# A change to a kernel

A Trainium2 kernel in Tile. Each change is traced through the code before it is run; then its result is given, and at the end why.

## The inputs

From the reference program:

~~~python
D_MODEL = 1024
BATCH = 1
SEQ = 2048
DEPTH = 2
DEC_BATCH = 8
DEC_SEQ = 4
PAST_LEN = 4096
PAGE_SIZE = 128
N_MIXERS = 2
N_ATTN_LAYERS = (DEPTH + N_MIXERS - 1) // N_MIXERS
N_RWKV_LAYERS = DEPTH // N_MIXERS
N_META = 16
RMS_EPS = 1e-6
A_HEADS = 16
A_KV_HEADS = 4
A_GROUP = A_HEADS // A_KV_HEADS
A_HEAD_DIM = 64
A_WIDTH = A_HEADS * A_HEAD_DIM
A_KV_WIDTH = A_KV_HEADS * A_HEAD_DIM
WINDOW = 128
BLOCK = 128
N_BUCKETS = 32
MAX_DISTANCE = 128
R_HEAD_DIM = 64
R_HEADS = D_MODEL // R_HEAD_DIM
R_WIDTH = R_HEADS * R_HEAD_DIM
DECAY_LORA = 64
ICLR_LORA = 64
GN_EPS = 64e-5
N_SHIFT_MIX = 6
kernel_name = "hybrid_swa_sink_rwkv7_step"
_drawn_inputs = setup_inputs
def setup_inputs(seed: int = 0) -> dict:
    key = jax.random.key(seed)
    ks = jax.random.split(key, 32)
    nrm = jax.random.normal
    f32 = jnp.float32
    NA, NR = N_ATTN_LAYERS, N_RWKV_LAYERS
    return {
        "x_prompt": nrm(ks[0], (BATCH, SEQ, D_MODEL), f32),
        "x_sample": nrm(ks[1], (DEC_BATCH, DEC_SEQ, D_MODEL), f32),
        "cache_win_k": nrm(ks[2], (NA, DEC_BATCH, min(WINDOW, PAST_LEN), A_KV_HEADS, A_HEAD_DIM), f32),
        "cache_win_v": nrm(ks[3], (NA, DEC_BATCH, min(WINDOW, PAST_LEN), A_KV_HEADS, A_HEAD_DIM), f32),
        "state_wkv": 0.3 * nrm(ks[4], (NR, DEC_BATCH, R_HEADS, R_HEAD_DIM, R_HEAD_DIM), f32),
        "state_shift": nrm(ks[5], (NR, DEC_BATCH, D_MODEL), f32),
        "meta_tokens": nrm(ks[6], (N_META, D_MODEL), f32),
        "rel_bias_table": 0.5 * nrm(ks[7], (N_BUCKETS, A_HEADS), f32),
        "norm_gain": 1.0 + 0.05 * nrm(ks[8], (DEPTH, D_MODEL), f32),
        "final_gain": 1.0 + 0.05 * nrm(ks[9], (D_MODEL,), f32),
        "attn_w_in": nrm(ks[10], (NA, D_MODEL, 2 * A_WIDTH + 2 * A_KV_WIDTH), f32) * D_MODEL ** -0.5,
        "attn_sinks": 0.5 * nrm(ks[11], (NA, A_HEADS), f32),
        "attn_w_out": nrm(ks[12], (NA, A_WIDTH, D_MODEL), f32) * A_WIDTH ** -0.5,
        "rwkv_mu": jax.random.uniform(ks[13], (NR, N_SHIFT_MIX, D_MODEL), f32),
        "rwkv_w_in": nrm(ks[14], (NR, 4, D_MODEL, R_WIDTH), f32) * D_MODEL ** -0.5,
        "rwkv_w0": -1.0 + 0.5 * nrm(ks[15], (NR, R_WIDTH), f32),
        "rwkv_w1": nrm(ks[16], (NR, D_MODEL, DECAY_LORA), f32) * D_MODEL ** -0.5,
        "rwkv_w2": 0.5 * nrm(ks[17], (NR, DECAY_LORA, R_WIDTH), f32) * DECAY_LORA ** -0.5,
        "rwkv_a0": 0.5 * nrm(ks[18], (NR, R_WIDTH), f32),
        "rwkv_a1": nrm(ks[19], (NR, D_MODEL, ICLR_LORA), f32) * D_MODEL ** -0.5,
        "rwkv_a2": 0.5 * nrm(ks[20], (NR, ICLR_LORA, R_WIDTH), f32) * ICLR_LORA ** -0.5,
        "rwkv_k_k": 0.85 + 0.05 * nrm(ks[21], (NR, R_WIDTH), f32),
        "rwkv_k_a": 1.0 + 0.05 * nrm(ks[22], (NR, R_WIDTH), f32),
        "rwkv_r_k": 0.1 * nrm(ks[23], (NR, R_HEADS, R_HEAD_DIM), f32),
        "rwkv_ln_gamma": 1.0 + 0.05 * nrm(ks[24], (NR, R_WIDTH), f32),
        "rwkv_ln_beta": 0.02 * nrm(ks[25], (NR, R_WIDTH), f32),
        "rwkv_w_out": nrm(ks[26], (NR, R_WIDTH, D_MODEL), f32) * R_WIDTH ** -0.5,
    }
def setup_inputs(seed=0):
    import zlib
    import numpy as np
    out = dict(_drawn_inputs(seed))
    spreads = {}
    factors = {'attn_sinks': 8.0, 'rwkv_k_k': 4.482, 'rwkv_ln_gamma': 2.707, 'rwkv_ln_beta': 6.633}
    for name, (base, spread) in spreads.items():
        noise = np.random.default_rng([zlib.crc32(name.encode()), seed]).standard_normal(out[name].shape)
        drawn = base * np.exp(spread * noise) if base else spread * noise
        out[name] = __import__('jax').numpy.asarray(drawn.astype(out[name].dtype))
    for name, factor in factors.items():
        out[name] = (out[name] * factor).astype(out[name].dtype)
    return out
~~~

## The kernel

This version passes the check below. Parts that the changes do not touch are left out, as marked.

~~~python
import math
from contextlib import ExitStack
import numpy as np
import concourse.bass as bass
import concourse.tile as tile
from concourse import mybir
from concourse._compat import with_exitstack
F32 = mybir.dt.float32
F16 = mybir.dt.float16
I32 = mybir.dt.int32
AF = mybir.ActivationFunctionType
ALU = mybir.AluOpType
AX = mybir.AxisListType
PSUM = bass.MemoryType.PSUM
DRAM = bass.MemoryType.DRAM
P = 128
D = 1024
KC = 8
NB = 8
NT_S = 4
WSC = 64.0
# ... lines 22 to 24 left out
def tile_hybrid_step(ctx: ExitStack, tc: tile.TileContext, a, o, c):
    nc = tc.nc
    v_, s_, g_, t_ = nc.vector, nc.scalar, nc.gpsimd, nc.tensor
    seq = a["x_prompt"].shape[1]
    NT = seq // P
    def mm(out, lhsT, rhs, start, stop, **kw):
        t_.matmul(out=out, lhsT=lhsT, rhs=rhs, start=start, stop=stop, **kw)
    def act(out, in_, func=AF.Identity, **kw):
        s_.activation(out=out, in_=in_, func=func, **kw)
    def tt(e, out, in0, in1, op):
        e.tensor_tensor(out=out, in0=in0, in1=in1, op=op)
    def stt(out, in0, scalar, in1, op0, op1):
        v_.scalar_tensor_tensor(out=out, in0=in0, scalar=scalar, in1=in1, op0=op0, op1=op1)
    def dma(out, in_):
        nc.sync.dma_start(out=out, in_=in_)
    cst = ctx.enter_context(tc.tile_pool(name="cst", bufs=1))
    dram = ctx.enter_context(tc.tile_pool(name="dram", bufs=1, space=DRAM))
    dramr = ctx.enter_context(tc.tile_pool(name="dramr", bufs=3, space=DRAM))
    ident = cst.tile([P, P], F32, name="ident")
# ... lines 44 to 57 left out
    def scratch(name, shape, dt=F32):
        return [dram.tile(shape(t), dt, name=f"{name}_{t}") for t in range(NT + 1)]
# ... lines 60 to 72 left out
        g_.tensor_scalar(out=ms[:n], in0=ssq[:n], scalar1=1.0 / D, scalar2=1e-6, op0=ALU.mult, op1=ALU.add)
# ... lines 74 to 76 left out
    def split(hi, lo, src, **kw):
        act(hi, src, **kw)
        tt(v_, lo, src, hi, ALU.subtract)
    def dense_ws(ps, w, x):
        for kc in range(KC):
# ... lines 82 to 84 left out
    def dense_xs(ps, w, x):
        for kc in range(KC):
            mm(ps, x(kc, 0), w(kc, 0), kc == 0, False)
            mm(ps, x(kc, 1), w(kc, 0), False, False)
            mm(ps, x(kc, 0), w(kc, 1), False, kc == KC - 1)
    def load_block(wpool, stg, tag, pieces, shape, name, gain=None, wtag=None, late=False, **kw):
        st = stg.tile([P] + shape, F32, name="wst", tag=tag, **kw)
        for dst, src in pieces:
            dma(dst(st), src)
        w = wpool.tile([P, shape[0], 2, shape[1]], F16, name=name, tag=wtag or name)
        if gain is not None:
            stt(st, st, WSC, gain.broadcast_to([P] + shape), ALU.mult, ALU.mult)
            split(w[:, :, 0, :], w[:, :, 1, :], st)
        else:
            act(w[:, :, 0, :], st, scale=WSC)
            if not late:
                stt(w[:, :, 1, :], st, WSC, w[:, :, 0, :], ALU.mult, ALU.subtract)
            else:
                act(st, st, scale=WSC)
# ... lines 104 to 109 stand in the diff
        res = []
        for u in range(2):
            i = 2 * kp + u
            h = 8 * (i // 4) + (i % 4)
# ... lines 114 to 119 left out
    ws = wsx.enter_context(tc.tile_pool(name="ws", bufs=1, reuse_waits="tile"))
    with ExitStack() as ph:
        cs = ph.enter_context(tc.tile_pool(name="c0", bufs=1))
        wk = ph.enter_context(tc.tile_pool(name="wk0", bufs=1))
        pd = ph.enter_context(tc.tile_pool(name="pd0", bufs=2, space=PSUM))
        pa = ph.enter_context(tc.tile_pool(name="pa0", bufs=1, space=PSUM))
        big = ph.enter_context(tc.tile_pool(name="big0", bufs=4))
# ... lines 127 to 149 left out
                    ps = pd.tile([P, 4, n], F32, name="pd", tag="pd")
# ... lines 151 to 165 left out
        w_g = [load_block(ws, big, "big", pair_cols(1536, i), [KC, P], f"wg{i}", gain0, f"ws{12 + i}") for i in range(8)]
# ... lines 167 to 170 left out
        fps = pd.tile([P, 512], F32, name="pd", tag="pd")
# ... lines 172 to 183 left out
            bps = pd.tile([P, 4, P], F32, name="pd", tag="pd")
# ... lines 185 to 188 left out
        v_.tensor_scalar(out=sinks, in0=sinks, scalar1=8.0, scalar2=None, op0=ALU.mult)
# ... lines 190 to 202 left out
            kp = wk.tile([P, 2, 2, nb], F16, name="kp", tag="kp", bufs=3)
            ps = pd.tile([P, 2, nb], F32, name="pd", tag="pd")
# ... lines 205 to 212 left out
                ps = pd.tile([P, 512], F32, name="pd", tag="pd")
# ... lines 214 to 222 left out
                ps = pd.tile([P, len(gs), nb], F32, name="pd", tag="pd")
# ... lines 224 to 232 left out
                ps = pd.tile([P, len(gs), nb], F32, name="pd", tag="pd")
# ... lines 234 to 247 left out
            es = wk.tile([P, 16], F32, name="es", bufs=3)
# ... lines 249 to 258 left out
            yp = wk.tile([P, 2, KC, n], F16, name="yp", tag="yp", bufs=1)
# ... lines 260 to 287 left out
                    pp = wk.tile([P, 4, P], F32, name="pp", tag="pp", bufs=2)
# ... lines 289 to 315 left out
        def sample_attend(y0):
# ... lines 317 to 368 left out
            for b in range(NB):
# ... lines 370 to 377 left out
                for kv in range(4):
                    hs, gi = slice((kv % 2) * 64, (kv % 2) * 64 + 64), kv // 2
# ... lines 380 to 385 left out
        nblk = len(blocks)
        prev = None
        late = min(2, nblk - 1)
        for b in range(nblk):
            kf, kp, vts, qp, qf_, gT = project(b, xb)
            if b + 1 < nblk:
                xb = prep(b + 1)
            else:
                w_o = [load_block(ws, big, "big", out_rows(kp, ch), [2, 512], f"wo{ch}{kp}", None, f"ws{ch * 4 + kp}", late=True) for ch in range(2) for kp in range(4)]
                w_r = [load_block(ws, big, "big", [(whole, rw[0][:, :, i * P:(i + 1) * P])], [KC, P], f"wr{i}", None,
                                  f"ws{8 + i}", late=True) for i in range(8)]
            if b == 0:
# ... lines 398 to 405 left out
                g_.memset(kprev, 0.0)
                v_.tensor_copy(out=kprev[:, :, :, 112:128], in_=kp[:, :, :, 16:32])
                vprev = smp.tile([P, 256], F32, name="vprev0")
                g_.memset(vprev, 0.0)
# ... lines 410 to 415 stand in the diff
                off = place[t][1]
                attend(t, kp, off, kprev, poff, vts[t], vprev, qp, gT, off)
                kprev, poff, vprev = kp, off, vts[t]
            if b == late:
# ... lines 420 to 426 left out
        v_.tensor_copy(out=kt_o.rearrange("p (i c) -> p i c", i=2), in_=ktm[:, 0:2, :])
# ... lines 428 to 430 left out
    with ExitStack() as ph:
        wp = ph.enter_context(tc.tile_pool(name="w1", bufs=1, reuse_waits="tile"))
        cs = ph.enter_context(tc.tile_pool(name="c1", bufs=1, reuse_waits="tile"))
        wk = ph.enter_context(tc.tile_pool(name="wk1", bufs=1, reuse_waits="tile"))
        big = ph.enter_context(tc.tile_pool(name="big1", bufs=4, reuse_waits="tile"))
        pd = ph.enter_context(tc.tile_pool(name="pd1", bufs=5, space=PSUM, reuse_waits="tile"))
        pm = ph.enter_context(tc.tile_pool(name="pm1", bufs=2, space=PSUM, reuse_waits="tile"))
        pl = ph.enter_context(tc.tile_pool(name="pl1", bufs=1, space=PSUM, reuse_waits="tile"))
        st_ = {"xlast": None}
        def stage1(b):
# ... lines 441 to 444 left out
            for t in blocks[b]:
                n, off = ntok(t), place[t][1]
                yp = wk.tile([P, 2, KC, n], F16, name="yp", tag="yp", bufs=2)
# ... lines 448 to 456 left out
                    ps = pd.tile([P, 512], F32, name="pd", tag="pd")
# ... lines 458 to 530 left out
        nblk = len(blocks)
# ... lines 532 to 565 left out
                ps = pd.tile([P, len(gs), nb], F32, name="pd", tag="pd")
# ... lines 567 to 579 left out
        for b in range(nblk):
# ... lines 581 to 591 left out
            for t in blocks[b]:
                n, off = ntok(t), place[t][1]
                res = big.tile([P, 2, 8, 64], F32, name="resv", tag="big")
                for ch in range(2):
                    ps = pd.tile([P, 512], F32, name="pd", tag="pd")
                    dense_xs(ps[:n], lambda kc, part: w_vv[ch * 4 + kc // 2][:, kc % 2, part, :],
                             lambda kc, part: prv[kc // 4][:, (kc // 2) % 2, part, kc % 2, off:off + n])
                    act(res[:n, :, 4 * ch:4 * ch + 4, :], ps[:n].rearrange("p (g e d) -> p e g d", e=2, d=64), scale=1.0 / WSC)
                dma(v_d[t].rearrange("n e x -> n (e x)"), res[:n].rearrange("p e g d -> p (e g d)"))
# ... lines 601 to 634 stand in the diff
        k_b = cs.tile([P, KC, 1], F32, name="k_b")
        v_.tensor_scalar(out=k_b, in0=k_a, scalar1=-0.5, scalar2=1.0, op0=ALU.mult, op1=ALU.add)
        k_h = cs.tile([P, KC, 1], F32, name="k_h")
        v_.tensor_scalar(out=k_h, in0=k_a, scalar1=0.5, scalar2=None, op0=ALU.mult)
# ... lines 639 to 651 left out
        v_.tensor_copy(out=smk_a, in_=smk_s[:, 0:32])
# ... lines 653 to 659 left out
        rst0 = cs.tile([P, 4 * 32], F16, name="rst0")
        dma(rst0, c["reset0"])
        l2s = []
        for i in range(2):
# ... lines 664 to 694 stand in the diff
        def begin(idx, t, off, n, kind):
            u = Unit()
            u.idx, u.t, u.off, u.n, u.kind = idx, t, off, n, kind
            u.nch = n // 32
            u.np = (u.nch + 1) // 2
            u.cols = slice(off, off + n)
            u.hn, u.hb, u.Z, u.LS = [], [], [], [None, None]
            return u
        def head_sums(u, selt, x, hs):
# ... lines 704 to 728 stand in the diff
            for q in range(2):
                ps = pz.tile([P, 4, n], F32, name="pz", tag="pz")
                for j in range(4):
                    gc = slice((half * 4 + j) * P, (half * 4 + j + 1) * P)
                    mm(ps[:, j, :], w2h[:, q, gc], u.l1[:, q, :], True, False)
                    mm(ps[:, j, :], w2l[:, q, gc], u.l2[:, q, :n], False, True)
                act(Pt if q == 0 else c32(aa), c32(ps), AF.Tanh, scale=0.5 / WSC)
            v_.tensor_scalar(out=Pt, in0=Pt, scalar1=DECAY, scalar2=DECAY, op0=ALU.mult, op1=ALU.add)
# ... lines 737 to 747 stand in the diff
                                   in_=lw[:, gr, 0, :].rearrange("p (b t) -> p b t", t=4)[:, :, 0:3])
                Pp = pp
                v_.tensor_copy(out=u.pe[:, hs], in_=lw[:, :, 0, 3:32:4])
# ... lines 751 to 764 stand in the diff
                gr = half * 4 + j
                act(aa[:, j, :], aa[:, j, :], scale=k_h[:, gr, :], bias=k_b[:, gr, :])
# ... lines 767 to 776 stand in the diff
            kh, BK = u.k, u.BK[half]
            tt(v_, kh, u.aa, kh, ALU.mult)
            tt(v_, BK[:, :, :nch, 32:64], c32(kh), c32(u.ip), ALU.mult)
            mk = smk_s if u.kind == "s" else smk
            for c2 in range(u.np):
                w = min(2, nch - 2 * c2)
# ... lines 783 to 802 stand in the diff
            n, nch = u.n, u.nch
# ... lines 804 to 810 stand in the diff
            for q in range(4):
                dma(u.ln_d[q].rearrange("c g i -> g c i"), nsq[4 * q:4 * q + 4, :n].rearrange("g (c i) -> g c i", i=32))
            if u.kind != "m":
                bps = pz.tile([P, 512], F32, name="pz", tag="pz")
# ... lines 815 to 818 left out
        def inverse(u):
            nch = u.nch
            nl = nch * 16
            la_d = dramr.tile([2, nl // 2, 32, 32], F32, name="la_d", tag=f"la_d{nch}")
            tt_d = dramr.tile([32, 4, 4 * nch * 32], F32, name="tt_d", tag=f"tt_d{nch}")
# ... lines 824 to 830 stand in the diff
                g_.memset(ln, 1.0)
# ... lines 832 to 855 stand in the diff
                decay(u, half)
                yield
                scores(u, half)
                if half == 0:
                    yield
            norms(u)
            inverse(u)
            yield
        Zcount = [0]
        def new_Z(u, ch):
            Z = Zs[Zcount[0] % nbuf["Z"]]
            Zcount[0] += 1
            for e in range(2):
                load_v(u, ch, e, Z)
            return Z
        def load_v(u, ch, e, Z):
            b0, r0 = OS[e].start, u.off + ch * 32
            dma(Z[b0 + 32:b0 + 64, e].rearrange("p g d -> p (g d)"), v_d[u.t][r0:r0 + 32, e, :])
        LScount = [0]
        def keys(u, c2):
            w = min(2, u.nch - 2 * c2)
            u.LS[c2] = [LSs[(LScount[0] + cc) % 4] for cc in range(w)]
            LScount[0] += 2
            for half in range(2):
                hs = slice(half * 4, half * 4 + 4)
                ps = pk.tile([P, 4, 2, 64], F32, name="kt", tag="kt", bufs=1)
                for j in range(4):
                    t_.transpose(out=ps[:w * 64, j].rearrange("p e d -> p (e d)"),
                                 in_=u.BK[half][:, j, 2 * c2:2 * c2 + w, :].rearrange("p c x -> p (c x)"), identity=ident)
                for cc in range(w):
                    for e in range(2):
                        act(u.LS[c2][cc][OS[e], e, hs, :], ps[cc * 64:cc * 64 + 64, :, e, :])
# ... lines 888 to 897 left out
        def chain(u, ch):
            Z, L, LS = u.Z[ch], u.L[ch // 2][:, :, ch % 2], u.LS[ch // 2][ch % 2]
            RU = pr.tile([P, 2, 4, 64], F32, name="RU", tag="RU", bufs=1)
            for i in range(4):
                for gh in range(2):
                    for e in range(2):
                        gr, q0 = gh * 4 + i, quad(e, gh)
                        mm(RU[q0:q0 + 32, 0, i, :], L[:, e, gr, 0:32], Z[:, e, gr, :], True, True)
            if ch + 1 < u.nch:
                Zn = new_Z(u, ch + 1)
                u.Z.append(Zn)
            elif u.next is not None:
                Zn = new_Z(u.next, 0)
                u.next.Z.append(Zn)
            else:
                Zn = None
            R0s = wk.tile([P, 4, 64], F32, name="R0s", tag="R0s", bufs=1)
            act(R0s, RU[:, 0])
# ... lines 916 to 929 stand in the diff
                for e in range(2):
                    for ch in range(u.nch):
                        mm(u.Y[e][32 * ch:32 * ch + 32, gr, :], u.L[ch // 2][:, e, ch % 2, gr, 32:64],
                           u.Z[ch][:, e, gr, :], True, True)
        def sample_chain(u):
# ... lines 935 to 966 stand in the diff
                if gr % 2 == 1:
                    yield
            RU = pr.tile([P, 2, 4, 64], F32, name="RU", tag="RU", bufs=1)
# ... lines 970 to 976 left out
            for e in range(2):
                ps = pz.tile([P, KC, 64], F32, name="pz", tag="pz")
                for gr in range(KC):
                    mm(ps[0:32, gr, :], L[OS[e], e, gr, 32:64], Z[OS[e], e, gr, :], True, True)
                tt(v_, ysum[:, e], ysum[:, e], ps[0:32], ALU.add)
                u.Y.append(ysum[:, e])
            yield
# ... lines 984 to 1003 stand in the diff
                        dma(so[b2, :, gr, :, e], sl[b2 * 64:b2 * 64 + 64, :, e])
                if gr % 2 == 1:
                    yield
# ... lines 1007 to 1035 left out
        def gate(u, ch):
# ... lines 1037 to 1039 left out
                u.xg = wk.tile([P, KC // 2, 2, 2, n], F16, name="xg", tag="xg", bufs=1)
                dma(u.xg.rearrange("p q h u n -> p (q h u) n"),
                    xg_d[bi].rearrange("p q h u n -> p (q h u) n")[:, :, off + u.off:off + u.off + n])
            hs = slice(4 * ch, 4 * ch + 4)
# ... lines 1044 to 1050 stand in the diff
            tt(v_, g4, g4, u.ytm[:n, :, hs, :].rearrange("p e g d -> p g e d"), ALU.mult)
            yps = pf.tile([P, 4, n], F32, name="yps", tag="pf")
            for j in range(4):
                t_.transpose(out=yps[:, j, :], in_=gt[:n, j * P:(j + 1) * P], identity=ident[:n, :n])
            yp = wk.tile([P, 2, 4, n], F16, name="yp", tag="yp", bufs=1)
# ... lines 1056 to 1058 left out
        def finish(u):
            group_norm(u)
            yield
            bonus(u)
            yield
            gate(u, 0)
            yield
            gate(u, 1)
            yield
        units = [(0, 0, 32, "m")] + [(t, 0, P, "p") for t in range(1, NT + 1)]
# ... lines 1069 to 1102 stand in the diff
            for j in range(4):
# ... lines 1104 to 1161 stand in the diff
        project_out(0)
_INS = ["x_prompt", "x_sample", "cache_win_k", "cache_win_v", "state_wkv", "state_shift", "meta_tokens",
        "rel_bias_table", "norm_gain", "final_gain", "attn_w_in", "attn_sinks", "attn_w_out", "rwkv_mu",
        "rwkv_w_in", "rwkv_w0", "rwkv_w1", "rwkv_w2", "rwkv_a0", "rwkv_a1", "rwkv_a2", "rwkv_k_k", "rwkv_k_a",
        "rwkv_r_k", "rwkv_ln_gamma", "rwkv_ln_beta", "rwkv_w_out"]
def _consts():
# ... lines 1168 to 1191 left out
    same = (jj[:, None] // 4 == t32[None, :] // 4).astype(f)
# ... lines 1193 to 1203 left out
    hs = np.zeros((P, KC, 32), f)
# ... lines 1205 to 1238 left out
~~~

## The check

Each version is built for the chip and then run in the instruction-level simulator with its race detector on. The run must end, and the outputs must be finite and agree with the reference within bounds. A version can fail by a data race, a semaphore race, a deadlock, NaN or inf, wrong values, a read of memory that it has not written, or a refusal by the build. The simulator fills memory that was never written with NaN and refuses most reads of bytes that still belong to an earlier tile. Tile gives a tile its slot at its first write; tiles of one tag take their slots in the order in which the code first writes them, while other ready work may be reordered; a deadlock over slots is found when the kernel is built.

## Change 1, to the kernel above

~~~diff
--- before.py
+++ after.py
@@ -104,6 +104,14 @@
                 tt(g_, w[:, :, 1, :], st, w[:, :, 0, :], ALU.subtract)
         return w
     whole = lambda st: st
+    rwg = a["rwkv_w_in"][0, 3].rearrange("(kc p) e -> p kc e", p=P)
+    rwo = a["rwkv_w_out"][0].rearrange("(kc p) e -> p kc e", p=P)
+    wsp_d = [[dram.tile([P, 2, 2, 512], F16, name=f"wsp{m}{i}") for i in range(8)] for m in range(2)]
+    def presplit(pool, tag, m, i):
+        ch, kp = i // 4, i % 4
+        w = load_block(pool, pool, tag, [(whole, (rwg, rwo)[m][:, 2 * kp:2 * kp + 2, ch * 512:(ch + 1) * 512])], [2, 512],
+                       f"ps{m}{i}", None, tag, late=True)
+        dma(wsp_d[m][i], w)
     rw = [a["rwkv_w_in"][0, i].rearrange("(kc p) e -> p kc e", p=P) for i in range(4)]
     def out_rows(kp, ch):
         cols = slice(ch * 512, ch * 512 + 512)
@@ -410,6 +418,10 @@
                 dma(vprev[112:128, :], v0[16:32, :])
                 poff = 0
                 meta_attend(y0)
+            if b + 1 < nblk:
+                per = -(-16 // (nblk - 1))
+                for x in range(b * per, min(16, b * per + per)):
+                    presplit(big, "big", x // 8, x % 8)
             for t in blocks[b]:
                 if t == 0:
                     continue
@@ -601,34 +613,34 @@
     wsx.close()
     with ExitStack() as ph:
         cs = ph.enter_context(tc.tile_pool(name="c2", bufs=1, reuse_waits="tile"))
-        rec = ph.enter_context(ExitStack())
-        wk = rec.enter_context(tc.tile_pool(name="wk2", bufs=1, reuse_waits="tile"))
-        pz = rec.enter_context(tc.tile_pool(name="pz", bufs=3, space=PSUM, reuse_waits="tile"))
-        pk = rec.enter_context(tc.tile_pool(name="pk", bufs=1, space=PSUM, reuse_waits="tile"))
-        pf = rec.enter_context(tc.tile_pool(name="pf", bufs=2, space=PSUM, reuse_waits="tile"))
-        pr = rec.enter_context(tc.tile_pool(name="pr", bufs=1, space=PSUM, reuse_waits="tile"))
-        nbuf = {"L": 6, "BK": 4, "Z": 5, "gt": 1, "k": 2}
+        es = ph.enter_context(tc.tile_pool(name="es", bufs=1, reuse_waits="tile"))
+        wk = ph.enter_context(tc.tile_pool(name="wk2", bufs=1, reuse_waits="tile"))
+        ls = ph.enter_context(tc.tile_pool(name="ls", bufs=1, reuse_waits="tile"))
+        pz = ph.enter_context(tc.tile_pool(name="pz", bufs=3, space=PSUM, reuse_waits="tile"))
+        pk = ph.enter_context(tc.tile_pool(name="pk", bufs=1, space=PSUM, reuse_waits="tile"))
+        pf = ph.enter_context(tc.tile_pool(name="pf", bufs=2, space=PSUM, reuse_waits="tile"))
+        pr = ph.enter_context(tc.tile_pool(name="pr", bufs=1, space=PSUM, reuse_waits="tile"))
+        nbuf = {"L": 6, "BK": 4, "Z": 5}
         def vec(name, key):
             x = cs.tile([P, KC, 1], F32, name=name)
             dma(x[:, :, 0], a[key][0].rearrange("(kc p) -> p kc", p=P))
             return x
         w2h = cs.tile([P, 2, D], F16, name="w2h")
         w2l = cs.tile([66, 2, D], F16, name="w2l")
-        bst = wk.tile([1, 2, D], F32, name="bst", tag="L", bufs=nbuf["L"])
         for q, (wn, bn) in enumerate((("rwkv_w2", "rwkv_w0"), ("rwkv_a2", "rwkv_a0"))):
-            st = wk.tile([P, D], F32, name="w2st", tag="L", bufs=nbuf["L"])
+            st = es.tile([P, D], F32, name="w2st", tag="BK", bufs=nbuf["BK"])
             dma(st[0:64], a[wn][0])
             dma(st[64:128], a[wn][0])
             act(st, st, scale=WSC)
             act(w2h[:, q, :], st)
             tt(v_, w2l[0:64, q, :], st[0:64], w2h[0:64, q, :], ALU.subtract)
-            dma(bst[:, q, :], a[bn])
-        act(bst, bst, scale=WSC)
-        bsp = wk.tile([1, 2, 2, D], F16, name="bsp", tag="L", bufs=nbuf["L"])
-        for q in range(2):
-            split(bsp[:, 0, q, :], bsp[:, 1, q, :], bst[:, q, :])
-        for part in range(2):
-            dma(w2l[64 + part:65 + part], bsp[:, part])
+            bst = es.tile([1, D], F32, name="bst", tag="BK", bufs=nbuf["BK"])
+            dma(bst, a[bn])
+            act(bst, bst, scale=WSC)
+            bsp = es.tile([1, 2, D], F16, name="bsp", tag="BK", bufs=nbuf["BK"])
+            split(bsp[:, 0], bsp[:, 1], bst)
+            for part in range(2):
+                dma(w2l[64 + part:65 + part, q, :], bsp[:, part])
         k_k = vec("k_k", "rwkv_k_k")
         v_.tensor_scalar(out=k_k, in0=k_k, scalar1=-1.0, scalar2=None, op0=ALU.mult)
         k_a = vec("k_a", "rwkv_k_a")
@@ -664,31 +676,30 @@
             l2 = cs.tile([66, 2, P], F16, name=f"l2_{i}")
             g_.memset(l2[64:66], 1.0)
             l2s.append(l2)
-        lng = cs.tile([P, 2, 8, 64], F32, name="lng")
-        lnb = cs.tile([P, 2, 8, 64], F32, name="lnb")
-        rwg = a["rwkv_w_in"][0, 3].rearrange("(kc p) e -> p kc e", p=P)
+        HS = [(0, slice(0, 64)), (1, slice(64, 128))]
+        OS = [slice(64, 128), slice(0, 64)]
+        LSs = []
+        for i in range(4):
+            st = ls.tile([P, 2, KC, 64], F32, name=f"LS_{i}", tag=f"LS_{i}")
+            for e, es_ in HS:
+                v_.tensor_copy(out=st[es_, e], in_=ident[es_, None, es_].broadcast_to([64, KC, 64]))
+            LSs.append(st)
+        Zs = [ls.tile([P, 2, KC, 64], F32, name=f"Z_{i}", tag=f"Z_{i}") for i in range(nbuf["Z"])]
+        for e in range(2):
+            for i in range(nbuf["Z"]):
+                (g_ if e else v_).memset(Zs[i][OS[e].start:OS[e].start + 32, e], 0.0)
+        lng = ls.tile([P, 2, 8, 64], F32, name="lng")
+        lnb = ls.tile([P, 2, 8, 64], F32, name="lnb")
         w_g = []
         def late_consts():
             for dst, key in ((lng, "rwkv_ln_gamma"), (lnb, "rwkv_ln_beta")):
                 gv = a[key].rearrange("o (g e d) -> o e g d", e=2, d=64)
                 for e in range(2):
                     dma(dst[:, e], gv[:, e].broadcast_to([P, 8, 64]))
-            for ch in range(2):
-                for kp in range(4):
-                    w_g.append(load_block(cs, wk, "L", [(whole, rwg[:, 2 * kp:2 * kp + 2, ch * 512:(ch + 1) * 512])],
-                                          [2, 512], f"wgg{ch}{kp}", bufs=nbuf["L"]))
-        HS = [(0, slice(0, 64)), (1, slice(64, 128))]
-        OS = [slice(64, 128), slice(0, 64)]
-        LSs = []
-        for i in range(4):
-            ls = cs.tile([P, 2, KC, 64], F32, name=f"LS_{i}")
-            for e, es in HS:
-                v_.tensor_copy(out=ls[es, e], in_=ident[es, None, es].broadcast_to([64, KC, 64]))
-            LSs.append(ls)
-        Zs = [wk.tile([P, 2, KC, 64], F32, name=f"Z_{i}") for i in range(nbuf["Z"])]
-        for e in range(2):
-            for i in range(nbuf["Z"]):
-                (g_ if e else v_).memset(Zs[i][OS[e].start:OS[e].start + 32, e], 0.0)
+            for i in range(8):
+                w = ls.tile([P, 2, 2, 512], F16, name=f"wgg{i}", tag=f"wg{i}")
+                dma(w, wsp_d[0][i])
+                w_g.append(w)
         c32 = lambda x: x.rearrange("p g (c j) -> p g c j", j=32)
         class Unit:
             pass
@@ -704,25 +715,25 @@
             hp = pz.tile([P, 512], F32, name="pz", tag="pz")
             for i in range(4):
                 mm(hp[32 * i:32 * i + 32, :u.n], selt[:, hs.start + i, :], x[:, i, :], True, True)
-            hq = wk.tile([P, P], F32, name="hq", tag="hq", bufs=4)
+            hq = es.tile([P, P], F32, name="hq", tag="hq", bufs=4)
             act(hq[:, :u.n], hp[:, :u.n])
             return hq
         def decay(u, half):
             n, nch, t = u.n, u.nch, u.t
             hs = slice(half * 4, half * 4 + 4)
             if half == 0:
-                u.pe = wk.tile([P, KC, 8], F32, name="pe", tag="pe", bufs=4)
-                u.l1 = wk.tile([P, 2, n], F16, name="l1", tag="l1", bufs=1)
+                u.pe = es.tile([P, KC, 8], F32, name="pe", tag="pe", bufs=4)
+                u.l1 = es.tile([P, 2, n], F16, name="l1", tag="l1", bufs=1)
                 dma(u.l1, lo_d[t][:, :, u.cols])
                 u.l2 = l2s[u.idx % 2]
                 dma(u.l2[0:64, :, :n], lo_d[t][0:64, :, u.cols])
-            u.r = r = wk.tile([P, 4, n], F32, name="r", tag="r", bufs=1)
+            u.r = r = es.tile([P, 4, n], F32, name="r", tag="r", bufs=1)
             dma(r, r_d[t][:, hs, u.cols])
-            u.k = k = wk.tile([P, 4, n], F32, name="k", tag="k", bufs=nbuf["k"])
+            u.k = k = es.tile([P, 4, n], F32, name="k", tag="k", bufs=2)
             dma(k, k_d[t][:, hs, u.cols])
             W = 33 if u.kind != "s" else 32
-            lw = wk.tile([P, 4, nch, W], F32, name="lw", tag="lw", bufs=1)
-            u.aa = aa = wk.tile([P, 4, n], F32, name="aa", tag="aa", bufs=1)
+            lw = es.tile([P, 4, nch, W], F32, name="lw", tag="lw", bufs=1)
+            u.aa = aa = es.tile([P, 4, n], F32, name="aa", tag="aa", bufs=1)
             if u.kind != "s":
                 g_.memset(lw[:, :, :, 0], 0.0)
             Pt = lw[:, :, :, W - 32:W]
@@ -737,11 +748,11 @@
             lwf = lw.rearrange("p g c j -> p (g c j)")
             mask = rst0 if u.kind == "s" else rst[:, :4 * nch * 33]
             v_.tensor_tensor_scan(out=lwf, data0=mask, data1=lwf, initial=0.0, op0=ALU.mult, op1=ALU.add)
-            u.ip = ip = wk.tile([P, 4, n], F32, name="ip", tag="ip", bufs=1)
+            u.ip = ip = es.tile([P, 4, n], F32, name="ip", tag="ip", bufs=1)
             act(c32(ip), Pt, AF.Exp, scale=-1.0)
             act(lwf, lwf, AF.Exp)
             if u.kind == "s":
-                pp = wk.tile([P, 4, 1, 32], F32, name="pp", tag="tmp", bufs=2)
+                pp = es.tile([P, 4, 1, 32], F32, name="pp", tag="tmp", bufs=2)
                 v_.memset(pp, 1.0)
                 for gr in range(4):
                     v_.tensor_copy(out=pp[:, gr, 0, :].rearrange("p (b t) -> p b t", t=4)[:, :, 1:4],
@@ -751,14 +762,20 @@
             else:
                 Pp = lw[:, :, :, 0:32]
                 v_.tensor_copy(out=u.pe[:, hs, :nch], in_=Pt[:, :, :, 31])
-            kk = wk.tile([P, 4, n], F32, name="kk", tag="kk", bufs=1)
+            kk = es.tile([P, 4, n], F32, name="kk", tag="kk", bufs=1)
             tt(v_, kk, k, k_k[:, hs].broadcast_to([P, 4, n]), ALU.mult)
-            sq = wk.tile([P, 4, n], F32, name="sq", tag="tmp", bufs=2)
+            sq = es.tile([P, 4, n], F32, name="sq", tag="tmp", bufs=2)
             act(sq, kk, AF.Square)
             u.hn.append(head_sums(u, sel, sq, hs))
-            BK = wk.tile([P, 4, 4, 64], F32, name="BK", tag="BK", bufs=nbuf["BK"])
+            if u.kind == "p":
+                BK = es.tile([P, 4, 4, 64], F32, name="BK", tag="BK", bufs=nbuf["BK"])
+            else:
+                if half == 0:
+                    u.BKs = (ls.tile([P, 2, 4, 1, 64], F32, name="BKm", tag="wg1") if u.kind == "m" else
+                             es.tile([P, 2, 4, 1, 64], F32, name="BKs", tag="BK", bufs=nbuf["BK"]))
+                BK = u.BKs[:, half]
             u.BK.append(BK)
-            tmp = wk.tile([P, 4, n], F32, name="tmp", tag="tmp", bufs=2)
+            tmp = es.tile([P, 4, n], F32, name="tmp", tag="tmp", bufs=2)
             stt(tmp, aa, 1.0, ip, ALU.add, ALU.mult)
             stt(BK[:, :, :nch, 0:32], c32(kk), -0.5, c32(tmp), ALU.mult, ALU.mult)
             for j in range(4):
@@ -767,10 +784,10 @@
             for c2 in range(u.np):
                 w = min(2, nch - 2 * c2)
                 cr = slice(2 * c2, 2 * c2 + w)
-                for e, es in HS:
-                    av = u.L[c2][es, e, :w, hs, :].rearrange("p c g x -> p g c x")
-                    tt(v_, av[:, :, :, 0:32], c32(kk)[es, :, cr], Pp[es, :, cr], ALU.mult)
-                    tt(v_, av[:, :, :, 32:64], c32(r)[es, :, cr], Pt[es, :, cr], ALU.mult)
+                for e, ps_ in HS:
+                    av = u.L[c2][ps_, e, :w, hs, :].rearrange("p c g x -> p g c x")
+                    tt(v_, av[:, :, :, 0:32], c32(kk)[ps_, :, cr], Pp[ps_, :, cr], ALU.mult)
+                    tt(v_, av[:, :, :, 32:64], c32(r)[ps_, :, cr], Pt[ps_, :, cr], ALU.mult)
         def scores(u, half):
             n, nch = u.n, u.nch
             hs = slice(half * 4, half * 4 + 4)
@@ -783,20 +800,20 @@
                 ps = pz.tile([P, 2, 4, 64], F32, name="pz", tag="pz")
                 for cc in range(w):
                     for j in range(4):
-                        for e, es in HS:
-                            mm(ps[OS[e], cc, j, :], BK[es, j, 2 * c2 + cc, :], u.L[c2][es, e, cc, half * 4 + j, :], True, True)
-                for e, es in HS:
+                        for e, ps_ in HS:
+                            mm(ps[OS[e], cc, j, :], BK[ps_, j, 2 * c2 + cc, :], u.L[c2][ps_, e, cc, half * 4 + j, :], True, True)
+                for e, ps_ in HS:
                     b0 = OS[e].start
                     la = u.LAs[32 * (1 - e):32 * (1 - e) + 32, half, 2 * c2:2 * c2 + w]
                     if u.kind == "s":
                         tt(v_, la, ps[b0:b0 + 32, :w, :, 0:32], smk_a[b0:b0 + 32, None, None, :].broadcast_to([32, w, 4, 32]), ALU.mult)
                     else:
                         act(la, ps[b0:b0 + 32, :w, :, 0:32])
-                for e, es in HS:
+                for e, ps_ in HS:
                     tt(v_, u.L[c2][OS[e], e, :w, hs, :], ps[OS[e], :w],
                        mk[OS[e], None, None, :].broadcast_to([64, w, 4, 64]), ALU.mult)
             if u.kind != "m":
-                rkh = wk.tile([P, 4, n], F32, name="rkh", tag="tmp", bufs=2)
+                rkh = es.tile([P, 4, n], F32, name="rkh", tag="tmp", bufs=2)
                 tt(v_, rkh, u.r, kh, ALU.mult)
                 u.hb.append(head_sums(u, rsel, rkh, hs))
         def norms(u):
@@ -804,7 +821,7 @@
             nps = pz.tile([P, 512], F32, name="pz", tag="pz")
             for i in range(2):
                 mm(nps[:16, :n], fold, u.hn[i][:, :n], i == 0, i == 1)
-            nsq = wk.tile([16, P], F32, name="nsq", tag="nsq", bufs=1)
+            nsq = es.tile([16, P], F32, name="nsq", tag="nsq", bufs=1)
             v_.tensor_scalar(out=nsq[:, :n], in0=nps[:16, :n], scalar1=1e-24, scalar2=None, op0=ALU.max)
             v_.reciprocal(out=nsq[:, :n], in_=nsq[:, :n])
             u.ln_d = dramr.tile([4, nch, 4, 32], F32, name="ln_d", tag=f"ln_d{nch}")
@@ -824,7 +841,14 @@
             for e in range(2):
                 dma(la_d[e].rearrange("l j i -> j l i"),
                     u.LAs[32 * e:32 * e + 32].rearrange("p h c g i -> p (h c g) i"))
-            LA = wk.tile([P, 32, 32], F32, name="LA", tag="LA", bufs=1)
+            eng = g_ if u.kind == "p" else v_
+            if u.kind == "m":
+                LA = ls.tile([P, 32, 32], F32, name="LAm", tag="wg2")
+                XX = ls.tile([P, 2, 16, 32], F32, name="Xm", tag="wg3")
+            else:
+                LA = wk.tile([P, 32, 32], F32, name="LA", tag="LA")
+                XX = wk.tile([P, 2, 16, 32], F32, name="X", tag="X")
+            X, XT = XX[:, 0], XX[:, 1]
             ln = wk.tile([P, 32], F32, name="ln", tag="ln", bufs=2)
             if nch < 4:
                 g_.memset(LA, 0.0)
@@ -832,24 +856,28 @@
             for hh in range(2):
                 dma(LA[hh * 64:hh * 64 + nl], la_d.rearrange("e l j i -> (e l) j i"))
                 dma(ln[hh * 64:hh * 64 + nl], u.ln_d.rearrange("q c g i -> (q c g) i"))
-            tt(g_, LA, LA, ln.unsqueeze(2).broadcast_to([P, 32, 32]), ALU.mult)
-            X = wk.tile([P, 16, 32], F32, name="X", tag="X", bufs=1)
+            tt(eng, LA, LA, ln.unsqueeze(2).broadcast_to([P, 32, 32]), ALU.mult)
             dma(X, c["laneid"])
-            XT = wk.tile([P, 16, 32], F32, name="XT", tag="XT", bufs=1)
             for j in range(31):
                 cc, w = j // 2 + 1, 31 - j
-                tt(g_, XT[:, :cc, :w], LA[:, j:j + 1, j + 1:].broadcast_to([P, cc, w]),
+                tt(eng, XT[:, :cc, :w], LA[:, j:j + 1, j + 1:].broadcast_to([P, cc, w]),
                    X[:, :cc, j:j + 1].broadcast_to([P, cc, w]), ALU.mult)
-                tt(g_, X[:, :cc, j + 1:], X[:, :cc, j + 1:], XT[:, :cc, :w], ALU.add)
-            tt(g_, X, X, ln[:, None, :].broadcast_to([P, 16, 32]), ALU.mult)
-            u.TT = TT = wk.tile([P, 4, 4, 32], F32, name="TT", tag="TT", bufs=2)
+                tt(eng, X[:, :cc, j + 1:], X[:, :cc, j + 1:], XT[:, :cc, :w], ALU.add)
+            tt(eng, X, X, ln[:, None, :].broadcast_to([P, 16, 32]), ALU.mult)
+            u.TT = TT = (ls.tile([P, nch, 4, 32], F32, name="TTm", tag="wg4") if u.kind == "m" else
+                         wk.tile([P, nch, 4, 32], F32, name="TT", tag="TT", bufs=2))
             for hh in range(2):
                 dma(tt_d[hh:32:2].rearrange("k q (l i) -> (q l) k i", i=32), X[hh * 64:hh * 64 + nl])
             dma(TT[:, :nch].rearrange("p c g i -> p (c g i)"), tt_d.rearrange("k q x -> q k x"))
         def quad(e, gh):
             return 32 * (gh + 2 * (1 - e))
         def elementwise(u):
-            u.L = [wk.tile([P, 2, 2, KC, 64], F32, name="L", tag="L", bufs=nbuf["L"]) for _ in range(u.np)]
+            if u.kind == "p":
+                u.L = [wk.tile([P, 2, 2, KC, 64], F32, name="L", tag="L", bufs=nbuf["L"]) for _ in range(u.np)]
+            elif u.kind == "m":
+                u.L = [ls.tile([P, 2, 1, KC, 64], F32, name="Lm", tag="wg0")]
+            else:
+                u.L = [es.tile([P, 2, 1, KC, 64], F32, name="Lsm", tag="BK", bufs=nbuf["BK"])]
             u.BK = []
             u.LAs = wk.tile([64, 2, u.nch, 4, 32], F32, name="LAs", tag="LAs", bufs=1)
             for half in range(2):
@@ -916,14 +944,14 @@
             solve(u, ch, Z, RU, R0s)
             Sp = pr.tile([P, KC, 64], F32, name="Sp", tag="Sp", bufs=1)
             for gr in range(KC):
-                for e, es in HS:
-                    mm(Sp[es, gr, :], LS[:, e, gr, :], Z[:, e, gr, :], True, True)
+                for e, ps_ in HS:
+                    mm(Sp[ps_, gr, :], LS[:, e, gr, :], Z[:, e, gr, :], True, True)
             if Zn is None:
-                u.S = wk.tile([P, KC, 64], F32, name="S", tag="tmp", bufs=2)
+                u.S = es.tile([P, KC, 64], F32, name="S", tag="tmp", bufs=2)
                 tt(v_, u.S, Sp, u.pe[:, :, ch:ch + 1].broadcast_to([P, KC, 64]), ALU.mult)
             else:
-                for e, es in HS:
-                    tt(v_, Zn[es, e], Sp[es], u.pe[es, :, ch:ch + 1].broadcast_to([64, KC, 64]), ALU.mult)
+                for e, ps_ in HS:
+                    tt(v_, Zn[ps_, e], Sp[ps_], u.pe[ps_, :, ch:ch + 1].broadcast_to([64, KC, 64]), ALU.mult)
         def outputs(u):
             u.Y = [pf.tile([P, KC, 64], F32, name=f"Y{e}", tag="pf") for e in range(2)]
             for gr in range(KC):
@@ -935,32 +963,32 @@
             sw = a["state_wkv"][0].rearrange("(bp b2) (g e) v k -> b2 v g bp e k", b2=2, e=2)
             so = o["new_wkv_s"][0].rearrange("(bp b2) (g e) v k -> b2 v g bp e k", b2=2, e=2)
             Z, L, LS = u.Z[0], u.L[0][:, :, 0], u.LS[0][0]
-            ysum = wk.tile([32, 2, KC, 64], F32, name="ysum", tag="ysum", bufs=1)
+            ysum = wk.tile([32, 2, KC, 64], F32, name="ysum", tag="LA")
             R0s = wk.tile([P, 4, 64], F32, name="R0s", tag="R0s", bufs=1)
             def old_state(gr):
-                sl = wk.tile([P, 4, 2, 64], F32, name="sl", tag="sl", bufs=2)
+                sl = es.tile([P, 4, 2, 64], F32, name="sl", tag="k", bufs=2)
                 for b2 in range(2):
                     for e in range(2):
                         dma(sl[b2 * 64:b2 * 64 + 64, :, e], sw[b2, :, gr, :, e])
                 ps = pz.tile([P, 4, P], F32, name="pz", tag="pz")
                 for bp in range(4):
                     t_.transpose(out=ps[:, bp, :], in_=sl[:, bp].rearrange("p e k -> p (e k)"), identity=ident)
-                ST = wk.tile([P, NB, 64], F32, name="ST", tag="gt", bufs=nbuf["gt"])
+                ST = es.tile([P, NB, 64], F32, name="ST", tag=("ip", "kk")[gr % 2], bufs=1)
                 act(ST.rearrange("p b v -> p (b v)"), ps.rearrange("p a b -> p (a b)"))
                 return ST
             for gr in range(KC):
                 ST = old_state(gr)
-                Am = wk.tile([P, NB, 64], F32, name="Am", tag="Am", bufs=1)
+                Am = es.tile([P, NB, 64], F32, name="Am", tag=("aa", "r")[gr % 2], bufs=1)
                 v_.memset(Am, 0.0)
-                for e, es in HS:
+                for e, ps_ in HS:
                     for b in range(NB):
-                        av = Am[es, b].rearrange("p (x t) -> p x t", x=2)[:, :, 4 * b:4 * b + 4]
-                        v_.tensor_copy(out=av, in_=L[es, e, gr].rearrange("p (x t) -> p x t", x=2)[:, :, 4 * b:4 * b + 4])
+                        av = Am[ps_, b].rearrange("p (x t) -> p x t", x=2)[:, :, 4 * b:4 * b + 4]
+                        v_.tensor_copy(out=av, in_=L[ps_, e, gr].rearrange("p (x t) -> p x t", x=2)[:, :, 4 * b:4 * b + 4])
                 ps = pz.tile([P, 512], F32, name="pz", tag="pz")
                 for b in range(NB):
-                    for e, es in HS:
-                        mm(ps[es, 0:64], Am[es, b, :], ST[es, b, :], b == 0, b == NB - 1)
-                for e, es in HS:
+                    for e, ps_ in HS:
+                        mm(ps[ps_, 0:64], Am[ps_, b, :], ST[ps_, b, :], b == 0, b == NB - 1)
+                for e, ps_ in HS:
                     q0 = quad(e, gr // 4)
                     act(R0s[q0:q0 + 32, gr % 4, :], ps[e * 64:e * 64 + 32, 0:64])
                     act(ysum[:, e, gr, :], ps[e * 64 + 32:e * 64 + 64, 0:64])
@@ -984,20 +1012,20 @@
             u.done = True
             for gr in range(KC):
                 ST = old_state(gr)
-                um = wk.tile([P, NB, 64], F32, name="um", tag="tmp", bufs=2)
+                um = es.tile([P, NB, 64], F32, name="um", tag="tmp", bufs=2)
                 for e in range(2):
                     tt(v_, um[OS[e]], Z[OS[e], e, gr, None, :].broadcast_to([64, NB, 64]),
                        bmk[OS[e]].unsqueeze(2).broadcast_to([64, NB, 64]), ALU.mult)
                 Sp = pz.tile([P, NB, 64], F32, name="pz", tag="pz")
-                for e, es in HS:
-                    mm(Sp[es].rearrange("p b v -> p (b v)"), LS[OS[e], e, gr, :],
+                for e, ps_ in HS:
+                    mm(Sp[ps_].rearrange("p b v -> p (b v)"), LS[OS[e], e, gr, :],
                        um[OS[e]].rearrange("p b v -> p (b v)"), True, True)
                 tt(v_, ST, ST, Sp, ALU.add)
                 tt(v_, ST, ST, u.pe[:, gr, :].unsqueeze(2).broadcast_to([P, NB, 64]), ALU.mult)
                 ps = pz.tile([P, 4, P], F32, name="pz", tag="pz")
                 for bp in range(4):
                     t_.transpose(out=ps[:, bp, :], in_=ST[:, 2 * bp:2 * bp + 2].rearrange("p b v -> p (b v)"), identity=ident)
-                sl = wk.tile([P, 4, 2, 64], F32, name="sl", tag="sl", bufs=2)
+                sl = es.tile([P, 4, 2, 64], F32, name="sl", tag="k", bufs=2)
                 act(sl.rearrange("p b e k -> p (b e k)"), ps.rearrange("p a b -> p (a b)"))
                 for b2 in range(2):
                     for e in range(2):
@@ -1044,7 +1072,7 @@
             ps = pf.tile([P, 512], F32, name="pd", tag="pf")
             dense_xs(ps[:n], lambda kc, part: w_g[ch * 4 + kc // 2][:, kc % 2, part, :],
                      lambda kc, part: u.xg[:, kc // 2, part, kc % 2, :])
-            gt = wk.tile([P, 512], F32, name="gt", tag="gt", bufs=nbuf["gt"])
+            gt = wk.tile([P, 512], F32, name="gt", tag="gt", bufs=1)
             act(gt[:n], ps[:n], AF.Tanh, scale=0.5 / WSC)
             stt(gt[:n], gt[:n], 1.0, ps[:n], ALU.add, ALU.mult)
             g4 = gt[:n].rearrange("p (g e d) -> p g e d", e=2, d=64)
@@ -1069,34 +1097,53 @@
         us = [begin(i, *x) for i, x in enumerate(units)]
         for i, u in enumerate(us):
             u.next = us[i + 1] if i + 1 < len(us) else None
-        for u in us[:2]:
+        sample = begin(len(us), 0, 32, 32, "s")
+        def sample_all():
+            sample.Z.append(new_Z(sample, 0))
+            keys(sample, 0)
+            yield
+            yield from sample_chain(sample)
+            yield from finish(sample)
+        for u in us[1::-1]:
             for _ in elementwise(u):
                 pass
         Z0 = new_Z(us[0], 0)
-        for e, es in HS:
-            g_.memset(Z0[es, e], 0.0)
+        for e, ps_ in HS:
+            g_.memset(Z0[ps_, e], 0.0)
         us[0].Z.append(Z0)
         keys(us[0], 0)
         late_consts()
-        for i in range(len(us) + 1):
+        background = sample_all()
+        for i, u in enumerate(us):
             work = []
-            if i + 2 < len(us):
-                work.append(elementwise(us[i + 2]))
+            if i + 2 <= len(us):
+                work.append(elementwise(us[i + 2] if i + 2 < len(us) else sample))
             if i >= 2:
                 work.append(finish(us[i - 1]))
-            u = us[i] if i < len(us) else None
+            if u.next is None:
+                work.append(background)
             for ch in range(4):
-                if u is not None and ch < u.nch:
+                if ch < u.nch:
                     chain(u, ch)
-                if u is not None and ch == 0 and u.np == 2:
+                if ch == 0 and u.np == 2:
                     keys(u, 1)
-                if i + 1 < len(us) and ch == 2:
-                    keys(us[i + 1], 0)
+                if u.next is not None and ch == 2:
+                    keys(u.next, 0)
                 for w in work:
                     next(w, None)
-                if u is not None and ch == 3 and u.kind == "p":
-                    outputs(u)
+            if u.kind == "p":
+                outputs(u)
+            if i + 2 == len(us):
+                w_o = []
+                for x in range(4):
+                    w = wk.tile([P, 2, 2, 2, 512], F16, name=f"woo{x}", tag="L", bufs=nbuf["L"])
+                    for y in range(2):
+                        dma(w[:, y], wsp_d[1][2 * x + y])
+                    w_o.append(w)
         S = us[-1].S
+        last = wk.tile([P, 2, D], F32, name="last", tag="L", bufs=nbuf["L"])
+        fg = last[:, 0]
+        dma(fg, a["final_gain"].rearrange("(o d) -> o d", o=1).broadcast_to([P, D]))
         so = wk.tile([64, KC, 2, 64], F32, name="so", tag="L", bufs=nbuf["L"])
         for hf in range(2):
             ps = pz.tile([P, 4, P], F32, name="pz", tag="pz")
@@ -1104,58 +1151,34 @@
                 t_.transpose(out=ps[:64, j, :], in_=S[:, hf * 4 + j, :], identity=ident)
             act(so[:, hf * 4:hf * 4 + 4].rearrange("p g e k -> p g (e k)"), ps[:64])
         dma(o["new_wkv_p"][0, 0].rearrange("h v k -> v h k"), so.rearrange("v g e k -> v (g e) k"))
-        rec.close()
-        wp = ph.enter_context(tc.tile_pool(name="w3", bufs=1, reuse_waits="tile"))
-        wk = ph.enter_context(tc.tile_pool(name="wk3", bufs=1, reuse_waits="tile"))
-        pd = ph.enter_context(tc.tile_pool(name="pd3", bufs=3, space=PSUM, reuse_waits="tile"))
-        pz = ph.enter_context(tc.tile_pool(name="pz3", bufs=2, space=PSUM, reuse_waits="tile"))
-        pk = pz
-        pf = ph.enter_context(tc.tile_pool(name="pf3", bufs=1, space=PSUM, reuse_waits="tile"))
-        pr = ph.enter_context(tc.tile_pool(name="pr3", bufs=1, space=PSUM, reuse_waits="tile"))
-        nbuf = {"L": 1, "BK": 2, "Z": 1, "gt": 2, "k": 1}
-        rwo = a["rwkv_w_out"][0].rearrange("(kc p) e -> p kc e", p=P)
-        w_o = [load_block(wp, wk, "h1", [(whole, rwo[:, 2 * kp:2 * kp + 2, ch * 512:(ch + 1) * 512])], [2, 512],
-                          f"woo{ch}{kp}", bufs=3) for ch in range(2) for kp in range(4)]
-        fg = wk.tile([P, D], F32, name="fg")
-        dma(fg, a["final_gain"].rearrange("(o d) -> o d", o=1).broadcast_to([P, D]))
-        sample = begin(0, 0, 32, 32, "s")
-        def sample_all():
-            for _ in elementwise(sample):
-                yield
-            Z = wk.tile([P, 2, KC, 64], F32, name="Z", tag="Z", bufs=nbuf["Z"])
-            for e in range(2):
-                g_.memset(Z[OS[e].start:OS[e].start + 32, e], 0.0)
-                load_v(sample, 0, e, Z)
-            sample.Z.append(Z)
-            keys(sample, 0)
-            yield
-            for _ in sample_chain(sample):
-                yield
-            for _ in finish(sample):
-                yield
+        lfree = [f"LS_{i}" for i in range(4) if LSs[i] is not sample.LS[0][0]]
+        zfree = [f"Z_{i}" for i in range(nbuf["Z"]) if Zs[i] is not sample.Z[0]]
         def project_out(t):
             n = P if t else 32
-            yp = wk.tile([P, 2, KC, n], F16, name="yo", tag="yo", bufs=3)
+            yp = ls.tile([P, 2, KC, n], F16, name="yo", tag=lfree[t % 3])
             dma(yp, y1_d[t])
-            h1 = wk.tile([P, D], F32, name="h1", tag="h1", bufs=3)
+            h1 = ls.tile([P, D], F32, name="h1", tag=zfree[t % 3])
             dma(h1[:n], h1_d[t] if t else h1_d[0][32:64])
             for ch in range(2):
                 sl = slice(ch * 512, (ch + 1) * 512)
-                ps = pd.tile([P, 512], F32, name="pd", tag="pd")
-                dense_xs(ps[:n], lambda kc, part: w_o[ch * 4 + kc // 2][:, kc % 2, part, :],
+                ps = pr.tile([P, 512], F32, name="po", tag="Sp", bufs=1) if ch else pf.tile([P, 512], F32, name="po", tag="pf")
+                dense_xs(ps[:n], lambda kc, part: w_o[ch * 2 + kc // 4][:, (kc // 2) % 2, kc % 2, part, :],
                          lambda kc, part: yp[:, part, kc, :])
                 stt(h1[:n, sl], ps[:n], 0.5 / WSC, h1[:n, sl], ALU.mult, ALU.add)
-            ot = wk.tile([P, D], F32, name="ot", tag="ot", bufs=2)
+            ot = ls.tile([P, D], F32, name="ot", tag=zfree[3]) if t % 2 else last[:, 1]
             rs = rms_scale(wk, h1, n, ot)
             stt(ot[:n], h1[:n], rs[:n, 0:1], fg[:n], ALU.mult, ALU.mult)
             if t == 0:
                 dma(o["y_sample"].rearrange("b t d -> (b t) d"), ot[:32])
             else:
                 dma(o["y_prompt"][0, (t - 1) * P:t * P, :], ot)
-        background = sample_all()
+        ending = finish(us[-1])
         for t in range(1, NT + 1):
-            for _ in range(2):
-                next(background, None)
+            for w in (ending, background, background):
+                next(w, None)
+            if t == NT:
+                for _ in ending:
+                    pass
             project_out(t)
         for _ in background:
             pass
~~~

### Trace

1. The diff, hunk by hunk.
 - Hunk 1: `wsp_d`, 16 DRAM tiles `[P, 2, 2, 512]` F16, and `presplit`, which takes staging and result from one pool under one tag.
 - Hunk 2: `presplit(big, "big", ...)` for blocks `b + 1 < nblk`.
 - Hunk 3: pools `es`, `wk`, `ls` replace `rec`/`wk`; PSUM pools unchanged; bias staging moves to tag `BK`.
 - Hunk 4: `LSs`, `Zs`, `lng`, `lnb` move into `ls`; `late_consts` loads `wg0..wg7` from `wsp_d[0]`.
 - Hunks 5-8: tiles move to `es`; the loop name `es` becomes `ps_`; kind "m" uses `wg1` for `BKm`; kind "s" uses `BK` for `BKs`.
 - Hunk 9: `inverse` chooses `eng`, joins X and XT, sizes TT by `nch`.
 - Hunks 10-13: `sample_chain` takes `ysum` from tag `LA`, `sl` from `k`, ST from `ip`/`kk`, Am from `aa`/`r`.
 - Last hunks: `background = sample_all()` starts inside the unit loop; `project_out` uses freed LS and Z tags, `last`, and PSUM tags `pf`/`Sp`; the pools of the second phase (`w3`, `wk3`, ...) go.

2. `presplit`. `per = -(-16 // (nblk - 1))` covers x = 0..15 over the blocks before the last, and the condition keeps the divisor from being 0. Staging is 2·512·4 = 4096 bytes and the result 2·2·512·2 = 4096 bytes, the same as a `[KC, P]` F32 staging tile, so tag `big` does not grow. Two of its four slots are needed at once. What else holds `big` at that point is in left-out lines, so nothing is concluded from it. The layout `[P, 2, 2, 512]` matches `w_g[...][:, kc % 2, part, :]`.

3. Bias staging. `dma(w2l[64 + part:65 + part, q, :], bsp[:, part])` moves `[1, D]` to `[1, D]`, for both parts and both q. Six tiles pass through four `BK` slots, and each is consumed before its successor needs the slot. All 66 rows of `w2l` are written. This closes.

4. Tags `wg0..wg4`. Could `late_consts` wait for ever on the meta tiles? Lm is last read in `chain(us[0], 0)`, along with TTm. That chain needs Z0, LS and TTm, whose loads are written before `late_consts`. Its own solve needs no DMA written later; `new_Z(us[1], 0)` feeds only Zn. Sizes: Lm 4096, LAm 4096, Xm 4096, TTm 512 bytes, against 4096 for a weight. No cycle here.

5. `BK` slots. At i the live ones are us[i] (until `keys(u, 1)` at ch 0), us[i+1] and us[i+2]: two each, and the first pair goes before the generator's first `next`. At i = 15 the sample takes Lsm and BKs, exactly the two that us[15] gave back. This fits.

6. `L` slots, six of 8192 bytes. At the end of i = 15, us[16] holds two and `outputs(us[15])` has read its two, so the four `woo` tiles fit. `last` and `so` come after `outputs(us[16])`. This fits.

7. Z and LS rotation at i = 16. us[16] starts at count 61 (slot 1), `chain(us[16], 0)` takes 62 (slot 2), the sample takes 63 (slot 3), and then us[16] takes slots 4 and 0. All five are distinct. The sample's LS index is 2, whose last reader was `chain(us[16], 0)`, already written. `lfree` = LS_0, LS_1, LS_3 and `zfree` = Z_0, Z_1, Z_2, Z_4. The removed memset of the sample's U rows leaves old finite values there. Whether `smk_s` masks them lies in lines 653 to 659, left out.

8. The sample now runs between chunks of us[16], so every single-slot tag shared by `chain` and `sample_chain` matters. The generator by hand at i = 16 (`u.next is None`):
 - ch 0: `chain(us[16], 0)`, `keys(u, 1)`, then `next(background)`: `new_Z`, `keys(sample, 0)`, yield.
 - ch 1: `chain(us[16], 1)`, then `next(background)` enters `sample_chain`: gr 0 and 1, up to `if gr % 2 == 1: yield`.
 - ch 2: `chain(us[16], 2)`, then gr 2 and 3. ch 3: `chain(us[16], 3)`, then gr 4 and 5.
 - gr 6 and 7, and the sample's RU, come only in the `project_out` loop.

9. Does a tile of the sample stay open across those yields under such a tag? `R0s = wk.tile([P, 4, 64], F32, name="R0s", tag="R0s", bufs=1)` stands in both functions, and `wk` is now the same pool `wk2`. The sample's R0s is first written at ch 1 by `act(R0s[q0:q0 + 32, gr % 4, :], ps[e * 64:e * 64 + 32, 0:64])` with gr = 0. It is still being written at gr = 7. Formerly `wk` had become `wk3` and no `chain` was left to run.

10. Follow `chain(us[16], 2)`. It first writes `RU = pr.tile(..., tag="RU", bufs=1)` by matmul, then `act(R0s, RU[:, 0])`. That R0s is second in the tag's order and needs the sample's R0s released. The chain's RU cannot be released until this `act` has read it.

11. Could the sample run ahead and release its R0s? gr 2 to 7 use pz, `k`, `ip`/`kk` and `aa`/`r`, none blocked by the chain, so reordering could finish them. After the loop the sample takes its own `RU = pr.tile(..., tag="RU", bufs=1)`, first written in code after the RU tiles of chunks 2 and 3. The sample's use of R0s after that is in lines 970 to 976, left out. The printed chain passes both to the solver, `solve(u, ch, Z, RU, R0s)`, and R0s carries the old-state term that the sample's solve must take in.

12. The cycle: chunk 2's `act(R0s, RU[:, 0])` waits for the sample's R0s; the sample's R0s waits for its solve; that solve needs the sample's RU; the sample's RU waits for chunk 2's RU; chunk 2's RU waits for that same `act`. Each tag has one slot and a fixed order of first writes, so no reordering breaks it. The single assumption is that the left-out lines read R0s together with RU or after it.

13. The rest. `ysum` under `LA`: the last LA is the sample's at i = 15, so it is free. `tmp` with two slots: S is read into `so` before the first `um` is written. Group `pf`: Y of us[16] is read by the first `next(ending)`, before `po` needs a slot. `project_out(NT)` follows the drained `ending`. PSUM stays at 3 + 1 + 2 + 2 = 8 banks, the number per partition that the Trainium skill gives. In SBUF, `ysum`, `sl` and `Am` now take slots of the tags `LA`, `k` and `aa`/`r`, so they add no space.

14. Weighing. The R0s/RU cycle holds on every schedule and is met when slots are assigned, before anything runs. The masked U rows and the `big` occupancy are only unseen lines. The forecast is a slot deadlock found by the build.

Verdict before the run: it deadlocks (chance of passing: 7 in 100).

### Result

The version deadlocked.

~~~text
DeadlockException: Deadlock detected!
Tile h1_31199 (needed by I-31200, InstDMACopy from kernel.py::39) is waiting for a slot of tag 'Z_1' of pool 'ls' (bufs=1); all of that tag's slots are held by Z_1_17732.
Tile h1_31398 (needed by I-31399, InstDMACopy from kernel.py::39) is waiting for a slot of tag 'Z_2' of pool 'ls' (bufs=1); all of that tag's slots are held by Z_2_17733.
Tile h1_31626 (needed by I-31627, InstDMACopy from kernel.py::39) is waiting for a slot of tag 'Z_0' of pool 'ls' (bufs=1); all of that tag's slots are held by Z_0_17731.
Tile yo_31197 (needed by I-31198, InstDMACopy from kernel.py::39) is waiting for a slot of tag 'LS_1' of pool 'ls' (bufs=1); all of that tag's slots are held by LS_1_17722.
Tile yo_31624 (needed by I-31625, InstDMACopy from kernel.py::39) is waiting for a slot of tag 'LS_0' of pool 'ls' (bufs=1); all of that tag's slots are held by LS_0_17719.
Tile last_31004 (needed by I-31005, InstDMACopy from kernel.py::39) is waiting for a slot of tag 'L' of pool 'wk2' (bufs=6); all of that tag's slots are held by L_28823, L_28824, woo0_30241, woo1_30244, woo2_30247, woo3_30250.
Tile yo_31896 (needed by I-31897, InstDMACopy from kernel.py::39) is waiting for a slot of tag 'LS_3' of pool 'ls' (bufs=1); all of that tag's slots are held by yo_31396.
Tile R0s_30557 (needed by I-30558, InstActivation from kernel.py::33) is waiting for a slot of tag 'R0s' (without tag= or offset=, a tile's tag is its name) of pool 'wk2' (bufs=1); all of that tag's slots are held by R0s_30435.
Tile xg_31818 (needed by I-31819, InstDMACopy from kernel.py::39) is waiting for a slot of tag 'xg' (without tag= or offset=, a tile's tag is its name) of pool 'wk2' (bufs=1); all of that tag's slots are held by xg_31460.
Tile sl_31272 (needed by I-31273, InstDMACopy from kernel.py::39) is waiting for a slot of tag 'k' of pool 'es' (bufs=2); all of that tag's slots are held by sl_31037, sl_31088.
[cut]
~~~

## Trying a fix

Step 12 found it. In the cut message, R0s_30557 (chunk 2's `act(R0s, RU[:, 0])`, I-30558) waits in `wk2` for R0s_30435, the sample's. The sample needs another slot. Tag `lw` of `es` is idle once `elementwise(sample)` ends and holds 2112 bytes against 1024.

~~~diff
--- before.py
+++ after.py
@@ -965,5 +965,5 @@
             Z, L, LS = u.Z[0], u.L[0][:, :, 0], u.LS[0][0]
             ysum = wk.tile([32, 2, KC, 64], F32, name="ysum", tag="LA")
-            R0s = wk.tile([P, 4, 64], F32, name="R0s", tag="R0s", bufs=1)
+            R0s = es.tile([P, 4, 64], F32, name="R0s", tag="lw", bufs=1)
             def old_state(gr):
                 sl = es.tile([P, 4, 2, 64], F32, name="sl", tag="k", bufs=2)
~~~

The sample's R0s can now stay open across its yields without holding the slot that chunks 2 and 3 need, so RU passes on in order. The last `lw` is written and read in the sample's second `decay`, at i = 15, and the pool does not grow. `xg` should pass cleanly: us[16] uses it at t = 3 and 4, the sample only afterwards. Left-out lines of the norm and the solver could still hide another shared slot or a wrong value. Chance of passing: 77 in 100.

The patched version passed the check.

The run confirms that moving the sample's R0s to `lw` lets the build order everything, and that the outputs stay within bounds; it was simulated, not run on a chip. The patch cures the fault. The sample's chain still runs between chunks of the last unit, no part of the change is given up and no space is added. The hunks were tested together, so none is proven alone.

## Why change 1 failed

The deciding rule, stated with the check, is that tiles of one tag are first written in code order. The printed lines also close the cycle without the sample's RU. The sample's R0s is written until gr 7, which comes in the `project_out` loop. Before that, the `so` block takes two `pz` tiles that transpose `S`, which chunk 3 makes. The `pz` tiles of gr 6 and 7 come after those two, so they wait for chunk 3; chunk 3 waits for chunk 2, and chunk 2 for R0s.

The first kernel was safe because `rec.close()` and the new pool `wk3` came before its sample, when no `chain` was left to run.

On a chip. The build stops while the instructions are being ordered, so no program exists and nothing reaches a chip.

The trace in hindsight. Steps 8 to 10 decided it: the sample's R0s stays open across the yields and chunk 2's R0s queues behind it. Step 11 is false in "none blocked by the chain": the `pz` tiles of gr 6 and 7 queue behind chunk 3. Step 12's assumption about left-out lines 970 to 976 is needed only for its RU cycle, which is likely real too; the deadlock does not need it. Step 1 misnumbers the later hunks: `inverse` is changed in hunks 11 and 12, and `sample_chain` in hunks 14 and 15. The slots recounted in step 7 agree with the message's LS_1, Z_1, Z_2 and Z_0. The patched version leaves the lines behind the doubts about masked U rows and `big` as they were, and it passed.

To carry over. When a generator is moved to run between steps of a loop, list every tag of which it holds a slot across a yield, and check whether the loop's steps written before its next turns need more slots of that tag than are left, and whether the holder's remaining uses must wait for those steps. The second wait can pass through a tag with several slots, as it did here through `pz` with three.
